# A change to a kernel

A Trainium2 kernel in raw Bass. Each change is traced through the code before it is run; then its result is given, and at the end why.

## The inputs

From the reference program:

~~~python
D_MODEL = 1024
BATCH = 1
SEQ = 256
DEPTH = 1
CHUNK = 64
DN_HEADS = 4
DN_DK = 128
DN_DV = 128
CONV_K = 4
SB_HEADS = 8
SB_DH = 64
SB_BLOCK = 128
N_EXPERTS = 16
N_GROUPS = 4
EXPERTS_PER_GROUP = N_EXPERTS // N_GROUPS
TOP_K = 2
D_FF_EXPERT = 512
LN_EPS = 1e-5
RMS_EPS = 1e-6
DEEPNORM_ALPHA = (2 * DEPTH) ** 0.25
DEEPNORM_BETA = (8 * DEPTH) ** -0.25
DN_WIDTH = DN_HEADS * DN_DK
DN_VWIDTH = DN_HEADS * DN_DV
SB_WIDTH = SB_HEADS * SB_DH
IN_WIDTHS = (DN_WIDTH, DN_WIDTH, DN_VWIDTH, DN_VWIDTH, DN_HEADS, DN_HEADS,
             SB_WIDTH, SB_WIDTH, SB_WIDTH, D_MODEL, D_MODEL)
D_IN = sum(IN_WIDTHS)
kernel_name = 'hybrid_deltanet_stickbreaking_grouped_moe'
_drawn_inputs = setup_inputs
def setup_inputs(seed: int = 0) -> dict:
    key = jax.random.key(seed)
    ks = jax.random.split(key, 20)
    f32 = jnp.float32
    def nrm(k, shape, scale):
        return jax.random.normal(k, shape, f32) * scale
    conv_ch = 2 * DN_WIDTH + DN_VWIDTH
    dt = jnp.exp(jax.random.uniform(ks[4], (DEPTH, DN_HEADS), f32, math.log(1e-3), math.log(1e-1)))
    return {
        'x': nrm(ks[0], (BATCH, SEQ, D_MODEL), 1.0),
        'w_in': nrm(ks[1], (DEPTH, D_MODEL, D_IN), D_MODEL ** -0.5),
        'conv_w': nrm(ks[2], (DEPTH, CONV_K, conv_ch), CONV_K ** -0.5),
        'dn_a_log': jnp.log(jax.random.uniform(ks[3], (DEPTH, DN_HEADS), f32, 1.0, 16.0)),
        'dn_dt_bias': dt + jnp.log(-jnp.expm1(-dt)),
        'dn_norm_w': 1.0 + nrm(ks[5], (DEPTH, DN_DV), 0.02),
        'p_a': nrm(ks[6], (DEPTH, DN_VWIDTH, D_MODEL), DN_VWIDTH ** -0.5),
        'p_b': nrm(ks[7], (DEPTH, SB_WIDTH, D_MODEL), SB_WIDTH ** -0.5),
        'w_out': nrm(ks[8], (DEPTH, D_MODEL, D_MODEL), DEEPNORM_BETA * D_MODEL ** -0.5),
        'ln1_g': 1.0 + nrm(ks[9], (DEPTH, D_MODEL), 0.02),
        'ln1_b': nrm(ks[10], (DEPTH, D_MODEL), 0.02),
        'w_router': nrm(ks[11], (D_MODEL, N_EXPERTS), D_MODEL ** -0.5),
        'router_bias': nrm(ks[12], (N_EXPERTS,), 0.01),
        'w_gate': nrm(ks[13], (DEPTH, N_EXPERTS, D_MODEL, D_FF_EXPERT), D_MODEL ** -0.5),
        'w_up': nrm(ks[14], (DEPTH, N_EXPERTS, D_MODEL, D_FF_EXPERT), D_MODEL ** -0.5),
        'w_down': nrm(ks[15], (DEPTH, N_EXPERTS, D_FF_EXPERT, D_MODEL), DEEPNORM_BETA * D_FF_EXPERT ** -0.5),
        'ln2_g': 1.0 + nrm(ks[16], (DEPTH, D_MODEL), 0.02),
        'ln2_b': nrm(ks[17], (DEPTH, D_MODEL), 0.02),
    }
def setup_inputs(seed=0):
    import zlib
    import numpy as np
    out = dict(_drawn_inputs(seed))
    spreads = {}
    factors = {'dn_norm_w': 4.445, 'ln2_g': 2.859, 'ln2_b': 2.874}
    for name, (base, spread) in spreads.items():
        noise = np.random.default_rng([zlib.crc32(name.encode()), seed]).standard_normal(out[name].shape)
        drawn = base * np.exp(spread * noise) if base else spread * noise
        out[name] = jnp.asarray(drawn.astype(out[name].dtype))
    for name, factor in factors.items():
        out[name] = (out[name] * factor).astype(out[name].dtype)
    return out
~~~

## The kernel

This version passes the check below. Parts that the changes do not touch are left out, as marked.

~~~python
from contextlib import ExitStack
import concourse.bass as bass
from concourse import mybir
import numpy as np
F32 = mybir.dt.float32
F32R = mybir.dt.float32r
I32 = mybir.dt.int32
ALU = mybir.AluOpType
ACT = mybir.ActivationFunctionType
AX_X = mybir.AxisListType.X
P = 128
D = 1024
KD = D // P
S = 256
TT = S // P
H = 4
U = TT * H
SH, DH = 8, 64
NE, NG, EPG = 16, 4, 4
# ... lines 20 to 27 left out
HALF = 2048
NSLOT = 4
NRAW = 8
LO_CUT = 1536
# ... lines 32 to 34 left out
STICK_UNIT = 12
# ... lines 36 to 40 left out
C_IDENT, C_TRIU, C_TRIL, C_ONES, C_NEG, C_LEV1 = (P * i for i in range(6))
# ... lines 42 to 70 left out
class Steps:
    def __init__(self, eng, sem):
        self.eng, self.sem, self.n = eng, sem, 0
    def then(self, ins):
        self.n += 1
        ins.then_inc(self.sem, 1)
        self.eng.wait_ge(self.sem, self.n)
def hybrid_moe_block(nc, consts, x, w_in, conv_w, dn_a_log, dn_dt_bias, dn_norm_w, p_a, p_b, w_out,
                     ln1_g, ln1_b, w_router, router_bias, w_gate, w_up, w_down, ln2_g, ln2_b, out):
    ctx = ExitStack()
    with ctx:
        def sem(name):
            return ctx.enter_context(nc.semaphore(name))
# ... lines 84 to 92 left out
        R_RAW, R_HI, R_LO = (region(NSLOT * 4 * HALF) for _ in range(3))
        R_X, R_QKV, R_CONV, R_Z = region(16 * KB), region(12 * KB), region(2 * H * (S + 4) * 4), region(4 * KB)
        R_SQ, R_SK, R_SV, R_GATE = region(4 * KB), region(4 * KB), region(4 * KB), region(16 * KB)
        R_B = [region(4 * KB) for _ in range(6)]
# ... lines 97 to 102 left out
        whi = place("whi", [P, NSLOT, HALF], R_HI, F32R)
        wlo = place("wlo", [P, NSLOT, HALF], R_LO, F32R)
# ... lines 105 to 107 left out
        xres = place("xres", [P, TT, D], R_X)
# ... lines 109 to 111 left out
        raw = place("raw", [P, 2, H, S + 4], R_CONV)
        L = place("L", [P, U, P], R_CONV)
        DEC = place("DEC", [P, U, P], R_CONV + 4 * KB)
        VB = place("VB", [P, U, P], R_CONV)
        KDEC = place("KDEC", [P, H, P], R_CONV + 4 * KB)
# ... lines 117 to 120 left out
        T = place("T", [P, U, P], R_B[1])
# ... lines 122 to 128 left out
        QKT = place("QKT", [P, U, P], R_B[5])
# ... lines 130 to 134 left out
        QS = place("QS", [P, H, P], R_B[3])
        VN = place("VN", [P, H, P], R_B[3] + 2 * KB)
        O = place("O", [P, U, P], R_B[4])
        OSQ = place("OSQ", [P, U, P], R_STICK)
        ON = place("ON", [P, U, P], R_B[0])
# ... lines 140 to 157 left out
        SEL = place("SEL", [P, 5, TT, P], R_GATE)
# ... lines 159 to 161 left out
        wr = place("wr", [P, KD, NE], R_SV + 2048)
# ... lines 163 to 174 left out
        def c(at, n=P):
            return cst[:, at:at + n]
        ident, triu, tril, ones, neg = (c(x_) for x_ in (C_IDENT, C_TRIU, C_TRIL, C_ONES, C_NEG))
# ... lines 178 to 187 left out
        ssq, rms = cols(U), cols(U)
# ... lines 189 to 197 left out
        psum = ctx.enter_context(nc.psum_tensor("psum", [P, 8, 512], F32))
        bank = [psum[:, i, :] for i in range(8)]
        def quads(t):
            return t.rearrange("p (k s) -> p k s", s=P)
        def quad(t, j):
            return t[:, j * P:(j + 1) * P]
        x_in = [sem(f"x_in{t}") for t in range(TT)]
        (ident_in, cst_in, small_in, ln1_in, ln2_in, wr_in, late_in, xres_in) = (sem(n) for n in (
            "ident_in", "cst_in", "small_in", "ln1_in", "ln2_in", "wr_in", "late_in", "xres_in"))
        raw_in = [sem(f"raw_in{i}") for i in range(NSLOT)]
        expert_in = [sem(f"expert_in{i}") for i in range(NRAW)]
        hi_done, lo_vector, lo_pool = sem("hi_done"), sem("lo_vector"), sem("lo_pool")
# ... lines 210 to 212 left out
        proj_a, proj_sb = sem("proj_a"), sem("proj_sb")
# ... lines 214 to 219 left out
        kk_psum, lq_sb, lt_psum, lt_sb, qkt_sb = (sem(n) for n in (
            "kk_psum", "lq_sb", "lt_psum", "lt_sb", "qkt_sb"))
        lev_mask, lev_y, lev_ysb, lev_p, lev_u, lev_tt, lev_t = (sem(n) for n in (
            "lev_mask", "lev_y", "lev_ysb", "lev_p", "lev_u", "lev_tt", "lev_t"))
        vk_psum, vb_sb = sem("vk_psum"), sem("vb_sb")
# ... lines 225 to 233 left out
        mix_psum, var1, rstd1, x1_sb, x1t_psum, x1t_sb = (sem(n) for n in ("mix_psum", "var1", "rstd1", "x1_sb", "x1t_psum", "x1t_sb"))
# ... lines 235 to 237 left out
        xg_psum, xgh_sb, xgl_sb, cur_sb, cg_sb = (sem(n) for n in ("xg_psum", "xgh_sb", "xgl_sb", "cur_sb", "cg_sb"))
        silu_sb, hid_sb, ht_psum, hth_sb, htl_sb = (sem(n) for n in ("silu_sb", "hid_sb", "ht_psum", "hth_sb", "htl_sb"))
        y_psum, yh_sb, yl_sb, sc_psum, sc_done = (sem(n) for n in ("y_psum", "yh_sb", "yl_sb", "sc_psum", "sc_done"))
        var2, rstd2, out_sb, out_done = sem("var2"), sem("rstd2"), sem("out_sb"), sem("out_done")
        bn_sem = sem("bn_sem")
        dve_steps, act_steps, pool_steps = sem("dve_steps"), sem("act_steps"), sem("pool_steps")
# ... lines 244 to 249 stand in the diff
        out_d = out.rearrange("b (t p) d -> (b t) p d", p=P)
        win_d, pa_d, pb_d, wout_d = (w.rearrange("l (k p) n -> (l p) k n", p=P) for w in (w_in, p_a, p_b, w_out))
        expert_d = [w_gate.rearrange("l e (p k) f -> (l e) p (k f)", k=KD),
                    w_up.rearrange("l e (p k) f -> (l e) p (k f)", k=KD),
                    w_down.rearrange("l e (p k) d -> (l e) p (k d)", k=KF)]
        def row(ap):
            return ap.partition_broadcast(P).rearrange("p a d -> p (a d)")
        def s4(t, n):
            return t[:, n % NSLOT, :].rearrange("p (k n) -> p k n", k=4)
        def s2(t, n):
            return t[:, n % NSLOT, :].rearrange("p (k n) -> p k n", k=2)
        def wait_split(eng, n, i=None):
            for lo_part in (lo_vector, lo_pool):
                eng.wait_ge(lo_part, (n + 1) + (0 if i is None else PASS * i))
        def raw_half(n):
            return wraw[:, n % NSLOT, :] if n < PRE else expert_raw[(n - PRE) % NRAW]
# ... lines 266 to 268 left out
        def unit_bank(u):
            return u % 4 if u < STICK_UNIT else u % 2
# ... lines 271 to 273 left out
        def _(sp):
            for t in range(TT):
                sp.dma_start(x0[:, t, :], x_d[t]).then_inc(x_in[t], 16)
            for n in range(PRE):
# ... lines 278 to 285 left out
                dst = s4(wraw, n) if n < PB0 else s2(wraw, n)
                sp.dma_start(dst, src).then_inc(raw_in[n % NSLOT], 16)
                if n == WO0:
                    sp.wait_ge(halves_used, 2 * NB)
                    for t in range(TT):
                        sp.dma_start(xres[:, t, :], x_d[t]).then_inc(xres_in, 16)
            def half_load(n, group):
                j, w = PASS_ORDER[(n - PRE) // 2]
                h = (n - PRE) % 2
                sp.dma_start(raw_half(n), expert_d[w][bass.ds(group * EPG + j, 1), :, h * HALF:(h + 1) * HALF]
# ... lines 296 to 303 left out
            for n in range(PRE + 1, PRE + PASS):
                if n >= PRE + NRAW:
                    wait_split(sp, n - NRAW)
                elif n >= PRE + NSLOT:
# ... lines 308 to 316 left out
            for t, half in [(t, half) for t in range(TT) for half in range(2)]:
                sp.wait_ge(out_sb, 2 * t + half + 1)
                hs_ = slice(half * 512, (half + 1) * 512)
# ... lines 320 to 322 left out
        def _(pe):
            mm, tr = nc.tensor.matmul, nc.tensor.transpose
            def mm3(o, wh, wl, vh, vl, start, stop):
                mm(o, wh, vh, start=start, stop=False)
                mm(o, wh, vl, start=False, stop=False)
                return mm(o, wl, vh, start=False, stop=stop)
# ... lines 329 to 334 left out
            for t in range(TT):
                pe.wait_ge(x_in[t], 16)
                for half in range(2):
                    for k in range(4):
                        last = tr(quad(bank[2 * t + half], k), quad(x0[:, t, :], 4 * half + k), ident)
                    last.then_inc(xt_psum, 1)
            keep_clock(20, idle[:, 0:P], idle[:, :], bank[7])
# ... lines 342 to 363 stand in the diff
                            last = mm3(o, xh[:, k, t], xl[:, k, t], s4(whi, n)[:, k % 4, :],
                                       s4(wlo, n)[:, k % 4, :], **fl)
                        final = sub == 1 or not channel_major
                        if final and part == 1 and k % 4 == 3:
                            last.then_inc(halves_used, 1)
                        elif final and part == 0 and k == KD - 1:
                            last.then_inc(proj_a, 1)
            def level_y(n):
                pe.wait_ge(lev_mask, n)
                for half in range(2):
                    pe.wait_ge(lev_t, 2 * (n - 1) + half + 1)
                    if n == 1:
                        pe.wait_ge(vb_sb, 1)
                    for j in range(4):
                        u = 4 * half + j
                        last = mm(quad(bank[4 + 2 * half], j), CM[:, u, :], T[:, u, :], start=True, stop=True)
                    last.then_inc(lev_y, 1)
            def level_p(n):
                for half in range(2):
                    pe.wait_ge(lev_ysb, 2 * (n - 1) + half + 1)
                    pe.wait_ge(lev_u, 2 * (n - 1) + half + 1)
                    for j in range(4):
                        u = 4 * half + j
                        last = mm(quad(bank[5 + 2 * half], j), Y[:, u, :], UT[:, u, :], start=True, stop=True)
                    last.then_inc(lev_p, 1)
            def level_t(n):
                for half in range(2):
                    pe.wait_ge(lev_u, 2 * n + half + 1)
                    for j in range(4):
                        u = 4 * half + j
                        last = tr(quad(bank[4 + 2 * half], j), UT[:, u, :], ident)
                    last.then_inc(lev_tt, 1)
            def scores(g):
                if g == 0:
                    pe.wait_ge(proj_sb, STICK_UNIT)
                else:
                    pe.wait_ge(obl_sb, g)
                for e in range(2):
                    rows = slice(e * DH, (e + 1) * DH)
# ... lines 403 to 414 left out
            def values(g):
                pe.wait_ge(s_att, g + 1)
                for e in range(2):
                    h = 2 * g + e
                    att = stick[:, 2, e, :]
                    o = bank[2][e * DH:(e + 1) * DH, :]
# ... lines 421 to 434 stand in the diff
            pe.wait_ge(wbal_sb, 1)
            for k in range(KD):
                last = mm3(bank[4][0:8, 0:S], wbah[:, k, :], wbal[:, k, :], xh[:, k, :], xl[:, k, :],
                           start=(k == 0), stop=(k == KD - 1))
            last.then_inc(ba_psum, 1)
            project(2, 0)
            pe.wait_ge(ba_sb, 1)
            for t in range(TT):
                last = tr(bank[4][:, S + t * 8:S + t * 8 + 8], baT[0:8, t * P:(t + 1) * P], cst[0:8, C_IDENT:C_IDENT + 8])
            last.then_inc(ba_psum, 1)
            project(2, 1)
            project(3, 0)
            project(3, 1)
# ... lines 448 to 452 left out
            project(4, 0)
            project(4, 1)
            pe.wait_ge(g_sb, 1)
            pe.wait_ge(rn_ln, 1)
            mm(bank[4][:, 0:U], triu, gg, start=True, stop=True)
            mm(bank[4][:, U:2 * U], ones, gg, start=True, stop=True).then_inc(gc_psum, 1)
            for u in range(U):
                last = mm(quad(bank[5 + u // 4], u % 4), GB[:, u, :], triu, start=True, stop=True)
            last.then_inc(gc_psum, 1)
            project(5, 0)
            project(5, 1)
            pe.wait_ge(qk_norm, 1)
            pe.wait_ge(dif_sb, 1)
            for u in range(U):
                last = mm(quad(kkb[u // 4], u % 4), head_tile(1, u), head_tile(1, u), start=True, stop=True)
            last.then_inc(kk_psum, 1)
            for u in range(U):
                last = mm(quad(qkb[u // 4], u % 4), head_tile(0, u), head_tile(1, u), start=True, stop=True)
            last.then_inc(kk_psum, 1)
            scores(0)
            project(6, 0)
            pe.wait_ge(lq_sb, 1)
            for u in range(U):
                last = tr(quad(kkb[u // 4], u % 4), L[:, u, :], ident)
            last.then_inc(lt_psum, 1)
            pe.wait_ge(lq_sb, 2)
            for u in range(U):
                last = tr(quad(qkb[u // 4], u % 4), QKT[:, u, :], ident)
            last.then_inc(lt_psum, 1)
            project(6, 1, ks=range(4))
            key_sums(0)
            project(6, 1, ks=range(4, KD))
            pe.wait_ge(lt_sb, 1)
            pe.wait_ge(qkt_sb, 1)
            for u in range(U):
                last = tr(quad(bank[5 + 2 * (u // H)], u % H), head_tile(2, u), ident)
# ... lines 489 to 557 left out
            project(10, 1, 1)
            pe.wait_ge(s1_sb, 1)
            pe.wait_ge(lev_u, 14)
            for h in range(H):
                last = mm(quad(bank[6], h), head_tile(1, H + h), S1[:, h, :], start=True, stop=True)
            last.then_inc(ks_psum, 1)
            for h in range(H):
                last = mm(quad(bank[7], h), head_tile(0, H + h), S1[:, h, :], start=True, stop=True)
            last.then_inc(ks_psum, 1)
            pe.wait_ge(obl_sb, 4)
            pe.wait_ge(proj_sb, 2 * NB)
            branch_b(0)
            pe.wait_ge(r1_sb, 1)
            for h in range(H):
                last = mm(quad(bank[4], h), UT[:, H + h, :], R1[:, h, :], start=True, stop=True)
# ... lines 573 to 575 left out
            for h in range(H):
                last = mm(quad(bank[6], h), QKT[:, H + h, :], VN[:, h, :], start=True, stop=True)
            last.then_inc(o_psum, 1)
            branch_b(2)
            def branch_a_t(t):
                pe.wait_ge(on_sb, t + 1)
                for h in range(H):
                    last = tr(quad(bank[5 + 2 * t], h), ON[:, t * H + h, :], ident)
# ... lines 584 to 596 left out
            def mix(t, hs, half):
                for kk in range(2):
                    k = 2 * hs + kk
                    ts, cs_ = slice(t * P, (t + 1) * P), slice(half * 512, (half + 1) * 512)
                    last = mm3(bank[2 * t + half], mh[:, k, ts], ml[:, k, ts], s2(whi, WO0 + hs)[:, kk, cs_],
                               s2(wlo, WO0 + hs)[:, kk, cs_], start=(k == 0), stop=(k == KD - 1))
# ... lines 603 to 606 left out
                for half in range(2):
                    last = mix(0, hs, half)
            last.then_inc(mix_psum, 1)
            for hs in range(4):
                last = mix(1, hs, 0)
            last.then_inc(mix_psum, 1)
# ... lines 613 to 626 stand in the diff
            mix(1, 0, 1).then_inc(halves_used, 1)
            x1_transposed(0)
            for hs in range(1, 4):
                mix(1, hs, 1).then_inc(halves_used, 1)
            logits(0)
            clock = dict(weights=mh[:, 6, 0:P], moving=mh[:, 6:8, :].rearrange("p k s -> p (k s)"), b=bank[7])
# ... lines 633 to 636 left out
            for t in range(TT):
                pe.wait_ge(lgt_sb, t + 1)
                last = tr(bank[6][:, t * NE:(t + 1) * NE], lgt[0:NE, t * P:(t + 1) * P], cst[0:NE, C_IDENT:C_IDENT + NE])
# ... lines 640 to 647 left out
            def gather(i):
                for half in range(2):
                    for k in range(4):
                        for t in range(TT):
                            last = mm(quad(bank[7 - 7 * half], k), x1k(t)[:, 4 * half + k, :],
# ... lines 653 to 659 left out
            for n in range(5):
                for t in range(TT):
                    last = tr(bank[1 + n // 2][:, (n % 2) * S + t * P:(n % 2) * S + (t + 1) * P], SEL[:, n, t, :], ident)
# ... lines 663 to 670 left out
            def expert_pass(i, last_pass):
                def half_ready(n):
                    wait_split(pe, n, i)
                def gate_or_up(m):
                    j, w = PASS_ORDER[m]
                    for h in range(2):
                        n = PRE + 2 * m + h
                        half_ready(n)
                        for k in range(4):
                            kt = 4 * h + k
                            last = mm3(bank[2 * (j % 2) + w], xgh[:, kt, :], xgl[:, kt, :], s4(whi, n)[:, k, :],
# ... lines 682 to 739 left out
                for o in range(2):
                    os_ = slice(o * 512, (o + 1) * 512)
                    places = [(bank[[7, 4, 5, 6][2 * o + t]], slice(t * P, (t + 1) * P)) for t in range(TT)]
# ... lines 743 to 754 left out
        def _(act):
# ... lines 756 to 759 left out
            nc.scalar.copy(normw, raw[:, 0, 0, 0:1]).then_inc(table_in, 1)
# ... lines 761 to 766 left out
            for t in range(TT):
                for half in range(2):
                    act.wait_ge(xt_psum, 2 * t + half + 1)
                    nc.scalar.copy(xh[:, 4 * half:4 * half + 4, t * P:(t + 1) * P],
                                   quads(bank[2 * t + half])).then_inc(xh_sb, 1)
            def to_hi(n, i=None):
                if n < PRE:
                    act.wait_ge(raw_in[n % NSLOT], 16 * (n // NSLOT + 1))
                else:
                    m = n - PRE
                    turns = 0 if i is None else (PASS // NRAW * 16) * i
                    act.wait_ge(expert_in[m % NRAW], turns + 16 * (m // NRAW + 1))
                if n >= NSLOT:
                    act.wait_ge(halves_used, (n - NSLOT + 1) + (0 if i is None else PASS * i))
                nc.scalar.copy(whi[:, n % NSLOT, :], raw_half(n)).then_inc(hi_done, 1)
            def block_hi(b):
                to_hi(2 * b)
                to_hi(2 * b + 1)
            def evacuate(b, part):
                kind = BLOCKS[b][1]
                u = 2 * b + part
                o = bank[unit_bank(u)]
                o2 = o.rearrange("p (a s) -> p a s", a=2)
                if part == 0:
                    act.wait_ge(proj_a, b + 1)
                else:
                    act.wait_ge(halves_used, 2 * b + 2)
                a = slice(2 * part, 2 * part + 2)
                if kind == "qkv":
                    if u == 0:
# ... lines 797 to 803 stand in the diff
                    ins = nc.scalar.copy(skT[:, a, :], o2)
                elif kind == "sv":
                    ins = nc.scalar.copy(sv[:, part, :], o)
                elif kind == "z":
                    ins = nc.scalar.copy(zg[:, part * 512:(part + 1) * 512], o)
                else:
                    g = 4 * (b - 7) + 2 * part
                    ins = nc.scalar.copy(gates[:, g:g + 2, :], o2)
                ins.then_inc(proj_sb, 1)
            def silu_block(blk):
                act.wait_ge(conv_done, blk + 1)
                v = qkvT[:, 4 * blk:4 * blk + 4, :]
                a_(v, v, ACT.Silu).then_inc(silu_done, 1)
                if blk < 2:
                    act.wait_ge(silu_done, blk + 1)
                    if blk == 0:
# ... lines 820 to 826 stand in the diff
            nc.scalar.copy(wbah[:, :, :], wba).then_inc(wbah_sb, 1)
            evacuate(0, 0)
            evacuate(0, 1)
            block_hi(2)
            evacuate(1, 0)
            evacuate(1, 1)
            block_hi(3)
            act.wait_ge(ba_psum, 1)
            nc.scalar.copy(baT[0:8, :], bank[4][0:8, 0:S]).then_inc(ba_sb, 1)
            silu_block(0)
            act.wait_ge(ba_psum, 2)
            nc.scalar.copy(ba, bank[4][:, S:S + 16]).then_inc(ba_sb, 1)
            evacuate(2, 0)
            evacuate(2, 1)
            block_hi(4)
# ... lines 842 to 845 left out
            block_hi(5)
# ... lines 847 to 854 left out
            a_(rn[:, :].rearrange("p (b s) -> p b s", b=4), psum[:, 4:8, :], ACT.Ln,
# ... lines 856 to 860 left out
            block_hi(6)
# ... lines 862 to 865 left out
            def y_sb(n):
                for half in range(2):
                    act.wait_ge(lev_y, 2 * (n - 1) + half + 1)
                    nc.scalar.copy(Y[:, 4 * half:4 * half + 4, :], quads(bank[4 + 2 * half])).then_inc(lev_ysb, 1)
            def t_sb():
                for half in range(2):
                    act.wait_ge(lev_tt, half + 1)
                    nc.scalar.copy(T[:, 4 * half:4 * half + 4, :], quads(bank[4 + 2 * half])).then_inc(lev_t, 1)
            def scores_sb(g):
# ... lines 875 to 877 left out
                nc.scalar.copy(stick[:, 0, :, :], psum[:, 2:4, 0:384]).then_inc(z_sb, 1)
# ... lines 879 to 887 left out
            def branch_b(g):
                act.wait_ge(av_psum, g + 1)
                nc.scalar.copy(obh[:, g, :], bank[2][:, 0:S]).then_inc(obh_sb, 1)
# ... lines 891 to 899 left out
            nc.scalar.copy(LT[:, 4:8, :], quads(bank[4])).then_inc(lt_sb, 1)
            act.wait_ge(lt_psum, 2)
            nc.scalar.copy(QKT[:, :, :].rearrange("p (b j) c -> p b (j c)", b=2), psum[:, 5:7, :]).then_inc(qkt_sb, 1)
# ... lines 903 to 916 left out
            to_hi(18)
# ... lines 918 to 920 left out
            to_hi(19)
# ... lines 922 to 926 left out
            to_hi(20)
# ... lines 928 to 930 left out
            to_hi(21)
# ... lines 932 to 936 left out
            to_hi(PB0)
            evacuate(10, 0)
            to_hi(PB0 + 1)
            act.wait_ge(u0_psum, 1)
            nc.scalar.copy(U0[:, :, :], quads(bank[6])).then_inc(u0_sb, 1)
            act.wait_ge(proj_sb, 14)
            a_(zg[:, :], zg[:, :], ACT.Silu).then_inc(zg_silu, 1)
            act.wait_ge(s1_psum, 1)
            nc.scalar.copy(S1[:, :, :], quads(bank[4])).then_inc(s1_sb, 1)
# ... lines 946 to 951 left out
            for h in range(H):
                ins = nc.scalar.mul(QS[:, h, :], quad(bank[7], h), expg[:, H + h:H + h + 1])
            ins.then_inc(qs_sb, 1)
            to_hi(PA0)
            act.wait_ge(vn_psum, 1)
            nc.scalar.copy(VN[:, :, :], quads(bank[4])).then_inc(vn_sb, 1)
            act.wait_ge(proj_sb, 2 * NB)
            a_(gates[:, KD:2 * KD, :], gates[:, KD:2 * KD, :], ACT.Sigmoid).then_inc(gates_sb, 1)
            output_squares(1)
            to_hi(PA0 + 1)
            def branch_a_hi(t):
                act.wait_ge(oat_psum, t + 1)
                nc.scalar.mul(oah[:, :, t * P:(t + 1) * P], quads(bank[5 + 2 * t]), normw).then_inc(oah_sb, 1)
            branch_a_hi(0)
            branch_a_hi(1)
            a_(gates[:, 0:KD, :], gates[:, 0:KD, :], ACT.Sigmoid).then_inc(gates_sb, 1)
            act.dma_start(lnp[:, 0, :], row(ln1_g)).then_inc(ln1_in, 16)
# ... lines 969 to 975 stand in the diff
                if pair == 3:
                    to_hi(WO0 + 2)
                act.wait_ge(msum_sb, pair + 1)
                nc.scalar.copy(mh[:, 2 * pair:2 * pair + 2, :],
                               msum[:, pair % 2, :].rearrange("p (a s) -> p a s", a=2)).then_inc(mh_sb, 1)
            to_hi(WO0 + 3)
            act.wait_ge(wr_in, 16)
            for t in range(TT):
                for half in range(2):
                    act.wait_ge(x1t_psum, 2 * t + half + 1)
                    nc.scalar.copy(x1T[:, 4 * half:4 * half + 4, t * P:(t + 1) * P],
                                   quads(bank[2 * t + half])).then_inc(x1t_sb, 1)
                if t == 0:
                    for h in range(4):
                        to_hi(PRE + h)
                act.wait_ge(lgt_psum, t + 1)
                a_(lgt[0:NE, t * P:(t + 1) * P], bank[4 + t][0:NE, 0:P], ACT.Sigmoid).then_inc(lgt_sb, 1)
            act.wait_ge(x1_sb, 4)
            act.dma_start(lnp[:, 0, :], row(ln2_g)).then_inc(ln2_in, 16)
            act.dma_start(lnp[:, 1, :], row(ln2_b)).then_inc(ln2_in, 16)
            nc.scalar.mul(r2[:, :, :], xres[:, :, :], ALPHA).then_inc(r2_init, 1)
            def xg_hi(i):
                for half in range(2):
                    act.wait_ge(xg_psum, i * 2 + (half + 1))
                    nc.scalar.copy(xgh[:, 4 * half:4 * half + 4, :], quads(bank[7 - 7 * half])).then_inc(xgh_sb, 1)
            xg_hi(0)
            act.wait_ge(selt_psum, 1)
            for n in range(0, 5, 2):
                m = min(2, 5 - n)
                nc.scalar.copy(SELT[:, n:n + m, :], bank[1 + n // 2][:, 0:m * S].rearrange("p (n s) -> p n s", s=S))
            act.wait_ge(selt_psum, 2)
            nc.scalar.copy(cg, bank[6][:, 0:5 * EPG]).then_inc(selt_sb, 1)
            act.wait_ge(npass_sb, 1)
            before_last = act.value_load(small_i[0:1, 1:2], min_val=NG - 1, max_val=NPASS_MAX - 1)
            def expert_pass(i, last_pass):
                def matrix_hi(m):
                    for h in range(2):
                        to_hi(PRE + 2 * m + h, i)
# ... lines 1014 to 1019 left out
                def hid_t(j):
                    act.wait_ge(ht_psum, i * 4 + (j + 1))
                    nc.scalar.copy(hth[j % 2][:, :, :], quads(bank[4])).then_inc(hth_sb, 1)
# ... lines 1023 to 1040 left out
                if not last_pass:
                    xg_hi(i + 1)
                    to_hi(PRE + PASS, i)
                for o in range(2):
# ... lines 1045 to 1048 left out
                    nc.scalar.copy(yh[:, o * 512:(o + 1) * 512], bank[5 + o]).then_inc(yh_sb, 1)
                if not last_pass:
                    to_hi(PRE + PASS + 1, i)
# ... lines 1052 to 1056 left out
        def _(pool):
            nc.gpsimd.memset(raw[:, :, :, 0:3], 0.0).then_inc(pads, 1)
            steps = Steps(pool, pool_steps)
            def to_lo(n, i=None):
                pool.wait_ge(hi_done, (n + 1) + (0 if i is None else PASS * i))
                s = n % NSLOT
                nc.gpsimd.tensor_tensor(wlo[:, s, LO_CUT:], raw_half(n)[:, LO_CUT:], whi[:, s, LO_CUT:].bitcast(F32),
                                        ALU.subtract).then_inc(lo_pool, 1)
            def level_mask(n):
                if n > 1:
# ... lines 1067 to 1074 stand in the diff
            for n in (15, 16, 17):
                to_lo(n)
            level_mask(2)
            level_mask(3)
            to_lo(18)
            level_mask(4)
            to_lo(19)
            to_lo(20)
            level_mask(5)
            to_lo(21)
            level_mask(6)
            to_lo(PB0)
            to_lo(PB0 + 1)
            for t in range(TT):
                pool.wait_ge(rms_in, t + 1)
                hs_ = slice(t * H, (t + 1) * H)
                nc.gpsimd.tensor_tensor(rms[:, hs_], ssq[:, hs_], c(C_SMALL + 1, H), ALU.pow).then_inc(rms_done, 1)
                to_lo(PA0 + t)
            for n in range(WO0, WO0 + 4):
                to_lo(n)
            def power(t, var, ready):
                pool.wait_ge(var, t + 1)
                nc.gpsimd.tensor_tensor(rstd[:, t:t + 1], rstd[:, t:t + 1], c(C_SMALL + 1, 1), ALU.pow).then_inc(ready, 1)
            power(0, var1, rstd1)
            to_lo(PRE)
            power(1, var1, rstd1)
            for h in range(1, 4):
                to_lo(PRE + h)
# ... lines 1103 to 1105 left out
            def expert_pass(i, last_pass):
                pool.wait_ge(halves_used, PASS * i + (PRE + 1))
                nc.gpsimd.tensor_copy(selt_cur[:, :], SELT[:, bass.ds(i, 1), :].rearrange("p n s -> p (n s)")).then_inc(cur_sb, 1)
                for n in range(PRE + NSLOT, PRE + PASS + (0 if last_pass else NSLOT)):
                    to_lo(n, i)
# ... lines 1111 to 1116 left out
        def _(dve):
            v = nc.vector
            steps = Steps(dve, dve_steps)
            def to_lo(n, i=None):
                dve.wait_ge(hi_done, (n + 1) + (0 if i is None else PASS * i))
                s = n % NSLOT
                v.tensor_tensor(wlo[:, s, 0:LO_CUT], raw_half(n)[:, 0:LO_CUT], whi[:, s, 0:LO_CUT].bitcast(F32), ALU.subtract).then_inc(lo_vector, 1)
            def block_lo(b):
                to_lo(2 * b)
                to_lo(2 * b + 1)
            def u_update(n):
                for half in range(2):
                    dve.wait_ge(lev_p, 2 * (n - 1) + half + 1)
                    us = UT[:, 4 * half:4 * half + 4, :]
                    v.tensor_tensor(us, us, quads(bank[5 + 2 * half]), ALU.subtract).then_inc(lev_u, 1)
                    if n <= 4:
                        dve.wait_ge(lev_u, 2 * n + half + 1)
                        hs_ = slice(4 * half, 4 * half + 4)
                        v.transpose(T[:, hs_, :].rearrange("p u c -> p (u c)"),
                                    UT[:, hs_, :].rearrange("p u c -> p (u c)")).then_inc(lev_t, 1)
            def mask_scores(g):
                dve.wait_ge(z_sb, g + 1)
                diag = stick[:, 0, :, :].rearrange("p e (b s) -> p e b s", s=P)[:, :, 0:3:2, :]
                v.tensor_tensor(diag, diag, neg.unsqueeze(1).unsqueeze(1).to_broadcast([P, 2, 2, P]),
                                ALU.add).then_inc(z_masked, 1)
            def softplus(g):
# ... lines 1143 to 1146 left out
                steps.then(v.scalar_tensor_tensor(stick[:, 1, :, :], stick[:, 0, :, :], 0.0, stick[:, 1, :, :],
                                                  ALU.max, ALU.add))
                steps.then(v.tensor_copy(sph[:, :, :], stick[:, 1, :, :]))
                v.tensor_tensor(spl[:, :, :], stick[:, 1, :, :], sph[:, :, :].bitcast(F32), ALU.subtract).then_inc(s_sp, 1)
            def exponents(g):
                dve.wait_ge(cs_psum, g + 1)
                v.tensor_tensor(stick[:, 2, :, 0:S], stick[:, 0, :, 0:S], bank[2].rearrange("p (e s) -> p e s", e=2),
                                ALU.subtract)
                v.tensor_tensor(stick[:, 2, :, S:S + P], stick[:, 0, :, S:S + P],
                                bank[3][:, 0:2 * P].rearrange("p (e s) -> p e s", e=2), ALU.subtract).then_inc(s_t, 1)
            def branch_b(g):
                dve.wait_ge(obh_sb, g + 1)
                v.tensor_tensor(obl[:, g, :], bank[2][:, 0:S], obh[:, g, :].bitcast(F32), ALU.subtract).then_inc(obl_sb, 1)
            v.memset(idle[:, :], 0.0).then_inc(idle_set, 1)
            for t in range(TT):
                for half in range(2):
                    dve.wait_ge(xh_sb, 2 * t + half + 1)
# ... lines 1164 to 1170 stand in the diff
            v.tensor_tensor(wbal[:, :, :], wba, wbah[:, :, :].bitcast(F32), ALU.subtract).then_inc(wbal_sb, 1)
            dve.wait_ge(cw_psum, 1)
            v.tensor_copy(convw, bank[4][:, 0:CONV_K * 3 * H]).then_inc(cw_sb, 1)
            dve.wait_ge(cw_sb, 1)
            dve.wait_ge(pads, 1)
            def conv(blk):
                dve.wait_ge(proj_sb, 2 * blk + 2)
                for k in range(CONV_K):
                    for h in range(H):
                        j = 4 * blk + h
                        src, dst = raw[:, blk % 2, h, k:k + S], qkvT[:, j, :]
                        w = convw[:, k * 3 * H + j:k * 3 * H + j + 1]
                        if k == 0:
                            ins = v.tensor_scalar(dst, src, w, None, ALU.mult)
                        else:
                            ins = v.scalar_tensor_tensor(dst, src, w, dst, ALU.mult, ALU.add)
                    if k < CONV_K - 1:
                        steps.then(ins)
                ins.then_inc(conv_done, 1)
            block_lo(2)
            conv(0)
            block_lo(3)
# ... lines 1193 to 1197 left out
            steps.then(v.tensor_tensor(g3, ba3[:, :, H:2 * H], dtb.unsqueeze(1).to_broadcast([P, TT, H]), ALU.add))
            v.tensor_scalar(b3, ba3[:, :, 0:H], -1.0, None, ALU.mult).then_inc(gb_pre, 1)
            block_lo(4)
            conv(2)
            block_lo(5)
            dve.wait_ge(gb_exp, 1)
            v.tensor_scalar_add(gb2, gb2, 1.0)
            steps.then(v.scalar_tensor_tensor(gg, gg, 0.0, gb1, ALU.max, ALU.add))
            v.reciprocal(beta, gb2)
            steps.then(v.scalar_tensor_tensor(g3, g3, -1.0, nalog.unsqueeze(1).to_broadcast([P, TT, H]), ALU.mult, ALU.mult))
            v.tensor_copy(GB[:, :, :], gg.unsqueeze(2).to_broadcast([P, U, P])).then_inc(g_sb, 1)
            dve.wait_ge(rn_done, 1)
            qv, kv = (qkvT[:, 4 * i:4 * i + 4, :].rearrange("p a s -> p (a s)") for i in range(2))
            v.scalar_tensor_tensor(qv, qv, P ** -0.5, rn[:, 0:D], ALU.mult, ALU.mult)
            v.tensor_tensor(kv, kv, rn[:, D:2 * D], ALU.mult).then_inc(qk_norm, 1)
            block_lo(6)
            dve.wait_ge(gc_psum, 1)
            v.tensor_copy(gcum, bank[4][:, 0:U])
            v.tensor_copy(glast, bank[4][:, U:2 * U]).then_inc(gc_sb, 1)
            dve.wait_ge(gc_sb, 1)
            dve.wait_ge(gc_psum, 2)
            v.tensor_tensor(kdc, glast, gcum, ALU.subtract)
            for u in range(U):
                ins = v.tensor_scalar(DEC[:, u, :], quad(bank[5 + u // 4], u % 4),
                                      gcum[:, u:u + 1], 0.0, ALU.subtract, ALU.max)
            ins.then_inc(dif_sb, 1)
            dve.wait_ge(dec_exp, 1)
            dve.wait_ge(eg_done, 1)
            v.scalar_tensor_tensor(nbg, beta, -1.0, expg, ALU.mult, ALU.mult)
# ... lines 1227 to 1229 left out
            steps.then(v.tensor_tensor(DEC[:, :, :], DEC[:, :, :], tril.unsqueeze(1).to_broadcast([P, U, P]), ALU.mult))
            dve.wait_ge(kk_psum, 1)
            for u in range(U):
                ins = v.scalar_tensor_tensor(L[:, u, :], quad(kkb[u // 4], u % 4),
                                             beta[:, u:u + 1], DEC[:, u, :], ALU.mult, ALU.mult)
            ins.then_inc(lq_sb, 1)
            dve.wait_ge(kk_psum, 2)
            for t in range(TT):
                ins = v.tensor_tensor(QKT[:, 4 * t:4 * t + 4, :], quads(qkb[t]), DEC[:, 4 * t:4 * t + 4, :], ALU.mult)
            ins.then_inc(lq_sb, 1)
            mask_scores(0)
            to_lo(14)
# ... lines 1242 to 1258 stand in the diff
                ins = v.tensor_scalar(KDEC[:, h, :], quad(bank[4], h), kdc[:, h:h + 1], None, ALU.mult)
            ins.then_inc(vb_sb, 1)
            mask_scores(1)
            to_lo(16)
            to_lo(17)
            softplus(1)
# ... lines 1265 to 1269 left out
            to_lo(18)
# ... lines 1271 to 1273 left out
            to_lo(19)
# ... lines 1275 to 1277 left out
            to_lo(20)
# ... lines 1279 to 1281 left out
            to_lo(21)
            branch_b(3)
            to_lo(PB0)
            u_update(6)
            to_lo(PB0 + 1)
            def output_norm(t):
                hs_ = slice(t * H, (t + 1) * H)
                dve.wait_ge(osq_sb, t + 1)
                steps.then(v.tensor_reduce(ssq[:, hs_], OSQ[:, hs_, :], AX_X, ALU.add))
                v.tensor_scalar(ssq[:, hs_], ssq[:, hs_], 1.0 / P, RMS_EPS, ALU.mult, ALU.add).then_inc(rms_in, 1)
            def norm_gate(t):
# ... lines 1293 to 1295 left out
                for u in range(t * H, (t + 1) * H):
                    ins = v.scalar_tensor_tensor(ON[:, u, :], O[:, u, :], rms[:, u:u + 1],
                                                 zg[:, u * P:(u + 1) * P], ALU.mult, ALU.mult)
                ins.then_inc(on_sb, 1)
# ... lines 1300 to 1304 left out
            for h in range(H):
                ins = v.scalar_tensor_tensor(R1[:, h, :], quad(bank[6], h), nbg[:, H + h:H + h + 1],
                                             VB[:, H + h, :], ALU.mult, ALU.add)
            ins.then_inc(r1_sb, 1)
            norm_gate(0)
            to_lo(PA0)
            dve.wait_ge(o_psum, 2)
            dve.wait_ge(qs_sb, 1)
            v.tensor_tensor(O[:, H:U, :], QS[:, :, :], quads(bank[6]), ALU.add).then_inc(o_sb, 1)
            output_norm(1)
            def branch_a_lo(t):
                dve.wait_ge(oah_sb, t + 1)
                ts = slice(t * P, (t + 1) * P)
                v.scalar_tensor_tensor(oal[:, :, ts], quads(bank[5 + 2 * t]), normw, oah[:, :, ts].bitcast(F32),
                                       ALU.mult, ALU.subtract).then_inc(oal_sb, 1)
# ... lines 1320 to 1327 left out
            for pair in range(4):
# ... lines 1329 to 1332 left out
                ins = v.tensor_tensor(gp[4 + pair], gp[4 + pair], bank2(pair), ALU.mult)
# ... lines 1334 to 1339 left out
            def merge(pair):
# ... lines 1341 to 1345 left out
                v.tensor_tensor(merged(pair), gp[pair], gp[4 + pair], ALU.add).then_inc(msum_sb, 1)
            def merged_lo(pair):
                dve.wait_ge(mh_sb, pair + 1)
                ps = slice(2 * pair, 2 * pair + 2)
                v.tensor_tensor(ml[:, ps, :], merged(pair), mh[:, ps, :].bitcast(F32), ALU.subtract).then_inc(ml_sb, 1)
# ... lines 1351 to 1360 left out
            def norm_stats(t, count, done):
                dve.wait_ge(bn_sem, count)
                steps.then(v.bn_aggr(mv[:, 2 * t:2 * t + 2], st[:, t, :, :].rearrange("p h s -> p (h s)")))
                v.tensor_scalar_add(rstd[:, t:t + 1], mv[:, 2 * t + 1:2 * t + 2], LN_EPS).then_inc(done, 1)
            def normalise(dst, t, ready, done):
                steps.then(v.scalar_tensor_tensor(dst, dst, mv[:, 2 * t:2 * t + 1], lnp[:, 0, :], ALU.subtract, ALU.mult))
                dve.wait_ge(ready, t + 1)
                for half in range(2):
                    hs_ = slice(half * 512, (half + 1) * 512)
                    v.scalar_tensor_tensor(dst[:, hs_], dst[:, hs_], rstd[:, t:t + 1], lnp[:, 1, hs_],
                                           ALU.mult, ALU.add).then_inc(done, 1)
# ... lines 1372 to 1412 left out
            v.sem_inc(gsel_sb, 1)
# ... lines 1414 to 1423 left out
            def selection(n):
                for t in range(TT):
                    ins = v.tensor_scalar(SEL[:, n, t, :], iota, rank5[:, t * 5 + n:t * 5 + n + 1],
# ... lines 1427 to 1438 left out
            for t in range(TT):
                ins = v.tensor_scalar(comb[:, t * NE:(t + 1) * NE], comb[:, t * NE:(t + 1) * NE],
                                      wsum[:, t:t + 1], None, ALU.mult)
            steps.then(ins)
            for t in range(TT):
                v.tensor_copy(c5[:, t, 0:NG, :], comb[:, t * NE:(t + 1) * NE].rearrange("p (g j) -> p g j", j=EPG))
                ins = v.tensor_reduce(c5[:, t, NG, :], comb[:, t * NE:(t + 1) * NE].rearrange("p (g j) -> p j g", j=EPG),
                                      AX_X, ALU.add)
            ins.then_inc(sel_sb, 1)
            def xg_lo(i):
                for half in range(2):
                    dve.wait_ge(xgh_sb, i * 2 + (half + 1))
                    ks = slice(4 * half, 4 * half + 4)
                    v.tensor_tensor(xgl[:, ks, :], quads(bank[7 - 7 * half]), xgh[:, ks, :].bitcast(F32),
                                    ALU.subtract).then_inc(xgl_sb, 1)
# ... lines 1454 to 1467 left out
            def expert_pass(i, last_pass):
# ... lines 1469 to 1471 left out
                def hidden(j):
# ... lines 1473 to 1477 left out
                    v.scalar_tensor_tensor(hid[:, :], silu_g[:, :], cgcur[:, j:j + 1],
                                           bank[2 * (j % 2) + 1], ALU.mult, ALU.mult).then_inc(hid_sb, 1)
                def hid_t(j):
                    dve.wait_ge(hth_sb, i * 4 + (j + 1))
                    v.tensor_tensor(htl[j % 2][:, :, :], quads(bank[4]), hth[j % 2][:, :, :].bitcast(F32),
                                    ALU.subtract).then_inc(htl_sb, 1)
# ... lines 1484 to 1507 left out
                for o in range(2):
                    dve.wait_ge(yh_sb, i * 2 + (o + 1))
                    os_ = slice(o * 512, (o + 1) * 512)
                    v.tensor_tensor(yl[:, os_], bank[5 + o], yh[:, os_].bitcast(F32), ALU.subtract).then_inc(yl_sb, 1)
# ... lines 1512 to 1514 left out
                for o in range(2):
                    for t in range(TT):
# ... lines 1517 to 1519 left out
                        v.tensor_tensor(rs, rs, bank[[7, 4, 5, 6][m]], ALU.add).then_inc(sc_done, 1)
# ... lines 1521 to 1550 left out
~~~

## The check

Each version is built for the chip and then run in the instruction-level simulator with its race detector on. The run must end, and the outputs must be finite and agree with the reference within bounds. A version can fail by a data race, a semaphore race, a deadlock, NaN or inf, wrong values, a read of memory that it has not written, or a refusal by the build. The simulator fills memory that was never written with NaN and refuses most reads of bytes that still belong to an earlier tile.

## Change 1, to the kernel above

~~~diff
--- before.py
+++ after.py
@@ -244,6 +244,7 @@
         wbah_sb, wbal_sb, lgt_psum, lgt_sb = sem("wbah_sb"), sem("wbal_sb"), sem("lgt_psum"), sem("lgt_sb")
         table_in = sem("table_in")
         rn_ln = sem("rn_ln")
+        hi_first, lo_first = sem("hi_first"), sem("lo_first")
         idle_set = sem("idle_set")
         zg_silu, gates_sb = sem("zg_silu"), sem("gates_sb")
         x_d = x.rearrange("b (t p) d -> (b t) p d", p=P)
@@ -342,22 +343,27 @@
             pe.wait_ge(xl_sb, 4)
             def project(b, part, only=None, ks=range(KD)):
                 u = 2 * b + part
-                o = bank[unit_bank(u)]
                 channel_major = BLOCKS[b][1] not in ("sv", "z")
                 if only != 1:
-                    if u < STICK_UNIT and u >= 4:
+                    if u in (2, 3):
+                        pe.wait_ge(proj_sb, u - 1)
+                    elif u < STICK_UNIT and u >= 4:
                         pe.wait_ge(proj_sb, u - 3)
                     elif u >= STICK_UNIT:
                         pe.wait_ge(proj_sb, u - 1)
                 for sub in range(2 if channel_major else 1) if only is None else (only,):
                     a = (2 * part + sub) * P
+                    o, at_ = (bank[2 * sub + part], 0) if b == 0 else (bank[unit_bank(u)], sub * S)
                     for k in ks:
                         n = 2 * b + k // 4
-                        if k % 4 == 0 and part == 0 and sub == 0:
-                            wait_split(pe, n)
+                        if part == 0 and sub == 0:
+                            if k == 0 and b == 0:
+                                pe.wait_ge(lo_first, 1)
+                            elif k % 4 == 0 or (k == 2 and b == 0):
+                                wait_split(pe, n)
                         fl = dict(start=(k == 0), stop=(k == KD - 1))
                         if channel_major:
-                            last = mm3(o[:, sub * S:(sub + 1) * S], s4(whi, n)[:, k % 4, a:a + P],
+                            last = mm3(o[:, at_:at_ + S], s4(whi, n)[:, k % 4, a:a + P],
                                        s4(wlo, n)[:, k % 4, a:a + P], xh[:, k, :], xl[:, k, :], **fl)
                         else:
                             t = slice(part * P, (part + 1) * P)
@@ -421,14 +427,17 @@
                     mm(o[:, 0:S], sv[:, 0, h * DH:(h + 1) * DH], att[:, 0:S], start=True, stop=False)
                     last = mm(o[:, P:S], sv[:, 1, h * DH:(h + 1) * DH], att[:, S:S + P], start=False, stop=True)
                 last.then_inc(av_psum, 1)
-            for ks in (range(4), range(4, KD)):
+            for ks in (range(2), range(2, 4)):
                 for part in range(2):
-                    project(0, part, 0, ks)
-            project(0, 0, 1)
+                    for sub in range(2):
+                        project(0, part, sub, ks)
+            project(0, 0, 0, range(4, KD))
+            project(0, 0, 1, range(4, KD))
             pe.wait_ge(small_in, 16 * 5)
             nrow = CONV_K * 3 * H
             tr(bank[4][:, 0:nrow], cwrow[0:nrow, :], cst[0:nrow, C_IDENT:C_IDENT + nrow]).then_inc(cw_psum, 1)
-            project(0, 1, 1)
+            project(0, 1, 0, range(4, KD))
+            project(0, 1, 1, range(4, KD))
             project(1, 0)
             project(1, 1)
             pe.wait_ge(cw_sb, 1)
@@ -613,14 +622,15 @@
             def x1k(t):
                 return xres[:, t, :].rearrange("s (p k) -> s k p", k=KD)
             def x1_transposed(t):
-                pe.wait_ge(x1_sb, 2 * t + 2)
-                for half in range(2):
+                for half in range(2):
+                    pe.wait_ge(x1_sb, 2 * t + half + 1)
                     for k in range(4):
-                        last = tr(quad(bank[2 * t + half], k), x1k(t)[:, 4 * half + k, :], ident)
+                        last = tr(quad(bank[2 * t + half], k), quad(xres[:, t, :], 4 * half + k), ident)
                     last.then_inc(x1t_psum, 1)
             def logits(t):
-                pe.wait_ge(x1t_sb, 2 * t + 2)
                 for k in range(KD):
+                    if k % 4 == 0:
+                        pe.wait_ge(x1t_sb, 2 * t + k // 4 + 1)
                     last = mm(bank[4 + t][0:NE, 0:P], wr[:, k, :], x1T[:, k, t * P:(t + 1) * P],
                               start=(k == 0), stop=(k == KD - 1))
                 last.then_inc(lgt_psum, 1)
@@ -797,7 +807,11 @@
                         act.wait_ge(pads, 1)
                     if b == 2:
                         act.wait_ge(conv_done, 1)
-                    ins = nc.scalar.copy(raw[:, b % 2, a, 3:3 + S], o2)
+                    if b == 0:
+                        for sub in range(2):
+                            ins = nc.scalar.copy(raw[:, 0, 2 * part + sub, 3:3 + S], bank[2 * sub + part][:, 0:S])
+                    else:
+                        ins = nc.scalar.copy(raw[:, b % 2, a, 3:3 + S], o2)
                 elif kind == "sq":
                     ins = nc.scalar.mul(sqT[:, a, :], o2, DH ** -0.5)
                 elif kind == "sk":
@@ -820,7 +834,10 @@
                         act.wait_ge(cw_psum, 1)
                     dst = sqq[:, blk * D:(blk + 1) * D].rearrange("p (a s) -> p a s", a=4)
                     a_(dst, v, ACT.Square).then_inc(sq_done, 1)
-            block_hi(0)
+            act.wait_ge(raw_in[0], 16)
+            for part, done in ((slice(0, HALF // 2), hi_first), (slice(HALF // 2, HALF), hi_done)):
+                nc.scalar.copy(whi[:, 0, part], raw_half(0)[:, part]).then_inc(done, 1)
+            to_hi(1)
             block_hi(1)
             act.dma_start(cst[:, P:], consts[:, P:NCONST]).then_inc(cst_in, 16)
             act.wait_ge(small_in, 16 * 5)
@@ -969,7 +986,7 @@
             act.dma_start(lnp[:, 1, :], row(ln1_b)).then_inc(ln1_in, 16)
             act.dma_start(rbias, router_bias.partition_broadcast(P)).then_inc(late_in, 16)
             act.dma_start(late[:, :], consts[:, NCONST:NTABLE]).then_inc(late_in, 16)
-            act.dma_start(wr[:, :, :], w_router.rearrange("(p k) e -> p k e", k=KD)).then_inc(wr_in, 16)
+            act.dma_start(wr[:, :, :], w_router.rearrange("(k p) e -> p k e", p=P)).then_inc(wr_in, 16)
             to_hi(WO0)
             to_hi(WO0 + 1)
             for pair in range(4):
@@ -1067,8 +1084,14 @@
                     pool.wait_ge(lev_y, 2 * (n - 1))
                 m = c(C_LEV + n * P).unsqueeze(1).to_broadcast([P, U, P])
                 nc.gpsimd.tensor_tensor(CM[:, :, :], LT[:, :, :], m, ALU.mult).then_inc(lev_mask, 1)
-            for n in range(15):
+            for n in range(14):
                 to_lo(n)
+            pool.wait_ge(lq_sb, 1)
+            steps.then(nc.gpsimd.tensor_tensor(T[:, :, :], L[:, :, :], c(C_LEV1).unsqueeze(1).to_broadcast([P, U, P]),
+                                               ALU.mult))
+            nc.gpsimd.tensor_tensor(T[:, :, :], T[:, :, :], ident.unsqueeze(1).to_broadcast([P, U, P]),
+                                    ALU.add).then_inc(lev_t, 2)
+            to_lo(14)
             pool.wait_ge(cst_in, 16)
             pool.wait_ge(lt_sb, 1)
             level_mask(1)
@@ -1164,7 +1187,12 @@
                     ks, ts = slice(4 * half, 4 * half + 4), slice(t * P, (t + 1) * P)
                     v.tensor_tensor(xl[:, ks, ts], quads(bank[2 * t + half]), xh[:, ks, ts].bitcast(F32),
                                     ALU.subtract).then_inc(xl_sb, 1)
-            block_lo(0)
+            for part, ready, done in ((slice(0, HALF // 2), hi_first, lo_first),
+                                      (slice(HALF // 2, LO_CUT), hi_done, lo_vector)):
+                dve.wait_ge(ready, 1)
+                v.tensor_tensor(wlo[:, 0, part], raw_half(0)[:, part], whi[:, 0, part].bitcast(F32),
+                                ALU.subtract).then_inc(done, 1)
+            to_lo(1)
             block_lo(1)
             dve.wait_ge(small_in, 16 * 5)
             dve.wait_ge(wbah_sb, 1)
@@ -1242,17 +1270,14 @@
             softplus(0)
             to_lo(15)
             ident_b = ident.unsqueeze(1).to_broadcast([P, U, P])
-            dve.wait_ge(lq_sb, 1)
-            steps.then(v.tensor_tensor(T[:, :, :], L[:, :, :], c(C_LEV1).unsqueeze(1).to_broadcast([P, U, P]), ALU.mult))
-            v.tensor_tensor(T[:, :, :], T[:, :, :], ident_b, ALU.add)
             exponents(0)
             dve.wait_ge(lt_sb, 1)
             steps.then(v.tensor_tensor(UT[:, :, :], LT[:, :, :], c(C_LEV).unsqueeze(1).to_broadcast([P, U, P]), ALU.mult))
             steps.then(v.tensor_tensor(UT[:, :, :], UT[:, :, :], ident_b, ALU.add))
             v.sem_inc(lev_u, 2)
-            v.sem_inc(lev_t, 2)
             branch_b(0)
             dve.wait_ge(vk_psum, 1)
+            dve.wait_ge(lev_t, 2)
             for u in range(U):
                 v.tensor_scalar(VB[:, u, :], quad(bank[5 + 2 * (u // H)], u % H), beta[:, u:u + 1], None, ALU.mult)
             for h in range(H):
~~~

### Trace

1. Hunks in order.
- Two semaphores added: `hi_first`, `lo_first`.
- `project`: block 0 gets `bank[2 * sub + part]`, columns 0:256; units 2 and 3 wait on `proj_sb`; split waits change for `b == 0`.
- The block 0 call order becomes k 0-1, 2-3, 4-7 over part and sub.
- `x1_transposed`/`logits`: per-half waits on `x1_sb` and `x1t_sb`, and a contiguous feature order.
- `evacuate`: block 0 is two copies from two banks.
- ACT splits half 0 into columns 0:1024 and 1024:2048.
- The `wr` DMA uses `"(k p) e -> p k e"`.
- Pool builds `T` after `to_lo(13)` and adds 2 to `lev_t`.
- DVE splits its lo of half 0 at 1024, loses the `T` build and its `lev_t` increment, and waits `lev_t` 2 before `VB`.

2. Half 0 counts. ACT waits `raw_in[0]` 16, copies columns 0:1024 (`hi_first`=1), then 1024:2048 (`hi_done`=1), and `to_hi(1)` makes `hi_done`=2. DVE writes wlo 0:1024 after `hi_first` (`lo_first`=1), then 1024:1536 after `hi_done` 1 (`lo_vector`=1). Pool writes 1536:2048 after `hi_done` 1 (`lo_pool`=1). Each old semaphore still gets one increment for half 0, so later values in `wait_split` and `to_lo` stay right. No column is missed.

3. Does PE read a k slice too early? `s4` gives 512 columns per k, so k 0-1 are columns 0:1024, covered by `lo_first`. At k=2, `k == 2 and b == 0` runs `wait_split(pe, 0)`, covering 1024:2048. At k=4, n=1 and the wait is for 2 on both. Only part 0, sub 0 waits, and it is first in each of the three rounds. For block 1, k=0 gives `wait_split(2)` as before. Reads are covered.

4. Block 0 accumulation. (part, sub) = (0,0) takes bank 0, (0,1) bank 2, (1,0) bank 1, (1,1) bank 3. The Trainium skill's PSUM page says a `first_mm` clears the bits of the whole bank in its quadrants, so interleaved groups that each use `first_mm` must not share one in the same quadrants. Here each of the four open groups owns a bank, and each starts once, at k=0. Banks 0-3 earlier held the x transposes; `pe.wait_ge(xl_sb, 4)` follows the last DVE read, itself behind the ACT reads.

5. Block 0 increments. `halves_used` fires on part 1, sub 1, k%4==3. In the k 2-3 round that call is the last of four, so 1 means half 0 is fully used. `project(0, 0, 1, range(4, KD))` gives `proj_a`=1 after sub 0 of part 0 has ended. `project(0, 1, 1, ...)` gives `halves_used`=2 last of all. Matmuls finish in program order, so both markers cover their predecessors.

6. Evacuation against reuse. `evacuate(0, 0)` reads banks 0 and 2 after `proj_a` 1, while PE writes banks 4, 1 and 3: no shared bank. `evacuate(0, 1)` reads banks 1 and 3. Unit 2 writes bank 2 after `proj_sb` 1, unit 3 writes bank 3 after `proj_sb` 2, unit 4 writes bank 0 after 1, unit 5 writes bank 1 after 2, and unit 6 writes bank 2 after 3. The ACT queue is strict FIFO, so the increment on the second copy follows the first. The destination `raw[:, 0, 2 * part + sub, ...]` matches `a = (2 * part + sub) * P`.

7. Could the new unit 2 and 3 waits close a cycle? ACT reaches `evacuate(0, 0)` after `block_hi(1)`, whose halves 2 and 3 are below NSLOT and need no `halves_used`. Its `proj_a` and `pads` come without unit 2. `evacuate(0, 1)` needs `halves_used` 2, issued before `project(1, 0)`. No cycle.

8. Router layout. x1T[p, k] is now feature k*128+p; `wr[p, k, e]` is row k*128+p of `w_router`. The contraction agrees. `gather` keeps `x1k`, matching the expert weights' `(p k)`. The DMA runs shrink to 16 floats, 64 bytes, still contiguous in the last dimension and of the same total size.

9. Early halves. `normalise` increments its `done` once per 512 columns, and the half transposes read columns `512*half` onward, exactly that part. The call that binds `done` to `x1_sb` is left out. Both mix banks of a token tile must already have been read by DVE, since the statistics over both halves come first in `norm_stats`. Transposes of half 0 beside the DVE write of half 1 touch disjoint bytes. `logits` reads k 0-3 after `x1t_sb` 2t+1 and k 4-7 after 2t+2; `wr_in` is awaited on ACT before any x1T copy, so x1t_sb 1 carries it. That place is sound.

10. Pool's reads for `T`. `L` is complete at `lq_sb` 1, whose increment sits on the last of eight FIFO DVE writes. Pool's `wait_ge(cst_in, 16)` now follows the read of `c(C_LEV1)`; are columns 640:768 loaded? One DMA fills all of `cst[:, P:]`. PE's `triu` matmul reads from that same DMA, and `gc_psum` 1 follows that matmul. DVE waits `gc_psum` before `L`, and Pool waits `lq_sb`. Whatever orders PE's read after the DMA (its wait is not printed) also orders Pool's read. The late wait does no harm.

11. Pool's write of `T`. Operands are F32 SBUF tiles with the broadcast form of `level_mask`; no PSUM operand. The second instruction reads `T` only after `steps.then` waits. Could `T`'s region R_B[1] still be in use, as the write is now earlier than on DVE? Other tenants of R_B[1] are in left-out lines. The printed 4 KiB `GB` is read before `gc_psum` 2, and `rn` before `qk_norm`, both ahead of `lq_sb` 1. Between the old and new places come score, softplus and lo work, whose printed destinations are the stick and weight tiles. Nothing printed conflicts.

12. `VB` is placed at R_CONV over `L`. Pool's last read of `L` precedes its `lev_t` increment, and the added `dve.wait_ge(lev_t, 2)` stands before the `VB` writes. PE's reads of `L` come before `vk_psum`. The same wait orders Pool's `T` writes before DVE's later `v.transpose` into `T`.

13. `lev_t` values. Pool adds 2 on its last instruction; `level_y(1)` waits 1 then 2. DVE's next increment follows `lev_p`, hence both waits of `level_y(1)`, so values cannot be met by the wrong increment. The Trainium skill's overview gives compute increments as 1; here `then_inc(lev_t, 2)` puts 2 on a tensor instruction. The old `v.sem_inc(lev_t, 2)` added 2 on its own instruction, so the value is ordinary for the semaphore, but no printed line shows it attached to a compute instruction. A build refusal stays a small possibility.

14. Deadlock through Pool. `lq_sb` 1 needs `kk_psum` 1, which follows `project(5, 1)`, so Pool's lo halves 0-11 suffice. Pool's `to_lo(13)` needs `hi_done` 14, with `to_hi(13)` waiting `halves_used` 10, reached in `project(4, 1)`. Half 14 belongs to block 7, after kk. DVE's `lev_t` wait needs only its own earlier `lq_sb`. No cycle.

15. Removed code. DVE's `lq_sb` wait covered only its own read of `L`, which is gone; `ident_b` is still defined and used for `UT`; `lev_u` still gets its 2.

16. Weighing. No fault is found. The riskiest new access is Pool's read of `L` against the `VB` overwrite, closed by `dve.wait_ge(lev_t, 2)`. Residual doubt is the increment by 2 and the unseen tenants of R_B[1]. The forecast is a pass.

Verdict before the run: it passes the check (chance of passing: 85 in 100).

### Result

The version passed the check.

## Why change 1 passed

A near version failed with a data race:

~~~text
RaceCondition: Single-core race (core 0)
WRITE(VB_66) without proper synchronization with prior op READ(L_64) which is Pool instruction #21, but this WRITE is only synchronized with Pool instructions through #20.
Prior Instruction I-4180 :  PL TensorTensor wait:S[lq_sb]>=1 out=[dt.float32@T_72_set:[[1024, 128], [1, 1024]]] in=[dt.float32@L_64_set:[[1024, 128], [1, 1024]], dt.float32@cst_125_set+640:[[1680, 128], [0, 8], [1, 128]]] op=AluOpType.mult  update:S[pool_steps]++1
[cut]
~~~

From that version to this one:

~~~diff
--- before.py
+++ after.py
@@ -797,5 +797,5 @@
                 u = 2 * b + part
                 o = bank[unit_bank(u)]
-                o2 = psum[:, part:part + 3:2, 0:S] if b == 0 else o.rearrange("p (a s) -> p a s", a=2)
+                o2 = o.rearrange("p (a s) -> p a s", a=2)
                 if part == 0:
                     act.wait_ge(proj_a, b + 1)
@@ -808,5 +808,9 @@
                     if b == 2:
                         act.wait_ge(conv_done, 1)
-                    ins = nc.scalar.copy(raw[:, b % 2, a, 3:3 + S], o2)
+                    if b == 0:
+                        for sub in range(2):
+                            ins = nc.scalar.copy(raw[:, 0, 2 * part + sub, 3:3 + S], bank[2 * sub + part][:, 0:S])
+                    else:
+                        ins = nc.scalar.copy(raw[:, b % 2, a, 3:3 + S], o2)
                 elif kind == "sq":
                     ins = nc.scalar.mul(sqT[:, a, :], o2, DH ** -0.5)
@@ -1274,4 +1278,5 @@
             branch_b(0)
             dve.wait_ge(vk_psum, 1)
+            dve.wait_ge(lev_t, 2)
             for u in range(U):
                 v.tensor_scalar(VB[:, u, :], quad(bank[5 + 2 * (u // H)], u % H), beta[:, u:u + 1], None, ALU.mult)
~~~

The easiest place to break is the reuse of `L`'s bytes. `L` and `VB` are both placed at `R_CONV`, and the change moves the read of `L` that builds `T` from DVE to Pool. On DVE, the queue order and `steps.then` put that read before the `VB` writes. On Pool, another engine must be waited for.

`dve.wait_ge(vk_psum, 1)` does not do it: PE's own transposes of `L` precede that increment, but nothing PE waits for there includes Pool's multiply. The added `dve.wait_ge(lev_t, 2)` does. Pool adds 2 to `lev_t` on its second instruction, which comes after `steps.then` has waited for the multiply that reads `L`. No other `lev_t` increment can come earlier, since DVE's next one waits on `lev_p`, and ACT's, in `t_sb`, wait on `lev_tt`.

The near version lacks that line. Its message names the pair: `WRITE(VB_66)` against `READ(L_64)` by Pool instruction #21, I-4180, the multiply with `cst` at +640, which is `C_LEV1`. The write was synchronised with Pool only through #20. The rule, from the message and the code, is that an overwrite needs a wait covering the last reader on another engine.

On a chip. No chip run of this version is shown, and a pass in the simulator leaves that open.

The trace in hindsight. The forecast was right, and step 12 decided it: it found `VB` over `L` and the wait that orders Pool's read.

Step 11 is incomplete in "come score, softplus and lo work": after `lq_sb` 1, DVE also writes `QKT`, at `R_B[5]`; that does not touch `T`. Step 14 is false in "needs only its own earlier `lq_sb`": Pool must first finish `to_lo(13)`, which needs `hi_done` 14. Neither alters the finding.

Steps 9, 10 and 11 rest partly on left-out lines: the `x1_sb` binding, the wait for `cst` on PE, and the other tenants of `R_B[1]`. The pass settles, for the simulator, step 13's increment by 2 and those tenants.

To carry over. When a read of a buffer moves to another engine and a later tile is placed over those bytes, check that the overwriting engine waits on a semaphore incremented after that read completes; a wait on a third engine counts only if that engine had waited for the reader, directly or through another engine's wait.
